# A change to a kernel

A Trainium2 kernel in raw Bass. Each change is traced through the code before it is run; then its result is given, and at the end why.

## The inputs

From the reference program:

~~~python
D_MODEL = 1024
BATCH = 1
SEQ = 128
DEPTH = 2
DEC_BATCH = 1
DEC_SEQ = 512
PAST_LEN = 128
GRID_W = 64
HEAD_DIM = 64
BLOCK = 128
ROPE_THETA = 10000.0
RET_HEADS = 4
RET_WIDTH = RET_HEADS * HEAD_DIM
GQA_HEADS = 4
GQA_KV_HEADS = 2
GQA_WIDTH = GQA_HEADS * HEAD_DIM
SSD_HEADS = 4
SSD_HEAD_DIM = 64
SSD_INNER = SSD_HEADS * SSD_HEAD_DIM
SSD_GROUPS = 2
SSD_STATE = 128
SSD_CONV = 3
SSD_CONV_DIM = SSD_INNER + 2 * SSD_GROUPS * SSD_STATE
SWA_HEADS = 4
SWA_KV_HEADS = 2
SWA_WIDTH = SWA_HEADS * HEAD_DIM
WINDOW = 128
MIX_WIDTH = RET_WIDTH + GQA_WIDTH + SSD_INNER + SWA_WIDTH
D_FF = -(-(8 * D_MODEL) // (3 * 256)) * 256
IN_SPLITS = (RET_WIDTH, RET_WIDTH, RET_WIDTH, RET_WIDTH,
             GQA_WIDTH, GQA_KV_HEADS * HEAD_DIM, GQA_KV_HEADS * HEAD_DIM,
             SSD_INNER, SSD_CONV_DIM, 2 * SSD_HEADS,
             SWA_WIDTH, SWA_KV_HEADS * HEAD_DIM, SWA_KV_HEADS * HEAD_DIM)
IN_WIDTH = sum(IN_SPLITS)
ALPHA = (2.0 * DEPTH) ** 0.25
~~~

The reference program's inputs, by name, type and shape:

~~~text
x_prompt: float32 [1, 128, 1024]
x_sample: float32 [1, 512, 1024]
cache_gqa_k: float32 [1, 2, 128, 2, 64]
cache_gqa_v: float32 [1, 2, 128, 2, 64]
cache_swa_k: float32 [1, 2, 128, 2, 64]
cache_swa_v: float32 [1, 2, 128, 2, 64]
state_ret: float32 [1, 2, 2, 4, 64, 64]
state_ssd: float32 [1, 2, 2, 4, 64, 128]
c: float32 [1, 1024]
c_ctx: float32 [1024]
ada_w: float32 [2, 1024, 6144]
ada_b: float32 [2, 6144]
w_in: float32 [2, 1024, 3080]
ret_decay: float32 [2, 2, 4]
ret_gn_g: float32 [2, 256]
gqa_q_norm: float32 [2, 64]
gqa_k_norm: float32 [2, 64]
ssd_conv_w: float32 [2, 3, 768]
ssd_conv_b: float32 [2, 768]
ssd_dt_bias: float32 [2, 2, 4]
ssd_a_log: float32 [2, 2, 4]
ssd_d: float32 [2, 4]
ssd_norm_g: float32 [2, 256]
swa_sink: float32 [2, 4]
w_out: float32 [2, 1024, 1024]
ln1_g: float32 [2, 1024]
ln1_b: float32 [2, 1024]
w_ffn_in: float32 [2, 1024, 5632]
w_ffn_out: float32 [2, 2816, 1024]
ln2_g: float32 [2, 1024]
ln2_b: float32 [2, 1024]
~~~

## The kernel

This version passes the check below. Parts that the changes do not touch are left out, as marked.

~~~python
from contextlib import ExitStack
import numpy as np
import concourse.bass as bass
from concourse import mybir
F32 = mybir.dt.float32
F32R = mybir.dt.float32r
ACT = mybir.ActivationFunctionType
ALU = mybir.AluOpType
AX = mybir.AxisListType.X
DM, DEPTH, HD, P = 1024, 2, 64, 128
CTX, LAT = 128, 512
TOK = CTX + LAT
NT = TOK // P
LT = LAT // P
CT = LT
KD = DM // P
# ... lines 17 to 22 stand in the diff
NMOD = 6 * DM // P
ALPHA = (2.0 * DEPTH) ** 0.25
SCALE = HD ** -0.5
NEG = -1.0e30
GRID = LAT + 3 * P
IN_SLABS = [("x", [(1792, 2048)], False), ("b", [(2048, 2304)], False), ("c", [(2304, 2560)], False),
            ("z", [(1536, 1792), (2560, 2568)], True), ("wq", [(2568, 2824)], True), ("wkv", [(2824, 3080)], True),
# ... lines 30 to 35 stand in the diff
ADA_GATE = KD // 2
RAW_COLS = KD * 264
GROUPS_BEFORE = [0]
for _, _, _tok in IN_SLABS:
    GROUPS_BEFORE.append(GROUPS_BEFORE[-1] + (NT if _tok else 4))
K_OUT = NIN
# ... lines 42 to 82 left out
def build(nc, x_prompt, x_sample, cache_gqa_k, cache_gqa_v, cache_swa_k, cache_swa_v, state_ret, state_ssd,
# ... lines 84 to 101 left out
    h_hi = fixed("h_hi", KD * TOK, F32R)[:].rearrange("p (k t) -> p k t", k=KD)
    h_lo = fixed("h_lo", KD * TOK, F32R)[:].rearrange("p (k t) -> p k t", k=KD)
# ... lines 104 to 111 left out
    mod = fixed("mod", NMOD * 2)[:].rearrange("p (m c) -> p m c", c=2)
    qk_gain = fixed("qk_gain", 384)
# ... lines 114 to 118 left out
    dec = fixed("dec", 5 * 12)[:].rearrange("p (i n) -> p i n", i=5)
# ... lines 120 to 137 left out
    g_qk = r0("g_qk", NT * 384).rearrange("p (t c) -> p t c", t=NT)
    g_v = r0("g_v", 6 * P).rearrange("p (t c) -> p t c", t=6)
    mix_s = r0("mix_s", NT * 256).rearrange("p (t c) -> p t c", t=NT)
# ... lines 141 to 168 left out
    mix_w = r3("mix_w", NT * 256).rearrange("p (t c) -> p t c", t=NT)
    mix_g = r3("mix_g", NT * 256).rearrange("p (t c) -> p t c", t=NT)
    mix_r = r3("mix_r", NT * 256).rearrange("p (t c) -> p t c", t=NT)
    rqT = r3("rqT", 2 * TOK).rearrange("p (j t) -> p j t", j=2)
    rkT = r3("rkT", 2 * TOK).rearrange("p (j t) -> p j t", j=2)
# ... lines 174 to 177 left out
    qkT = r3("qkT", 3 * 768).rearrange("p (j t) -> p j t", j=3)
    probs = r3("probs", 2 * TOK).rearrange("p (b c) -> p b c", b=2)
    pT = r3("pT", 2 * TOK).rearrange("p (b k q) -> p b k q", b=2, q=P)
# ... lines 181 to 187 stand in the diff
    r4b, _ = region(0)
    rsq = r4b("rsq", NT * 256).rearrange("p (t c) -> p t c", t=NT)
    rstat = r4b("rstat", 4 * 20).rearrange("p (i c) -> p i c", i=4)
    r4c, _ = region(0)
    toep_b = r4c("toep_b", GRID)
# ... lines 193 to 199 left out
    g_st = r7("g_st", 3 * 30).rearrange("p (i c) -> p i c", i=3)
# ... lines 201 to 219 left out
    hmid = r6("hmid", 2 * TOK).rearrange("p (b t) -> p b t", b=2)
# ... lines 221 to 224 left out
    def k_(name):
        lo, hi = CONST_AT[name]
        return cst[:, lo:hi]
    ident, ones, upper, lower = k_("ident"), k_("ones"), k_("upper"), k_("lower")
    ps = ctx.enter_context(nc.psum_tensor("ps", [P, 8 * 512], F32))[:]
    bank = [ps[:, 512 * b:512 * (b + 1)] for b in range(8)]
# ... lines 231 to 250 left out
    fm_turned = sem("fm_turned")
    fm_mid = sem("fm_mid")
    h_ready = sem("h_ready")
    in_done = sem("in_done")
    in_out = sem("in_out")
# ... lines 256 to 280 left out
    skip_ready = sem("skip_ready")
    ssd_gated = sem("ssd_gated")
    rms_act = sem("rms_act")
    mix_ready = sem("mix_ready")
    roped = sem("roped")
    g_normed = sem("g_normed")
    g_rms = sem("g_rms")
# ... lines 288 to 299 left out
    ret_d = sem("ret_dve")
    ret_a = sem("ret_act")
# ... lines 302 to 333 left out
    with nc.Block() as block:
# ... lines 335 to 347 left out
        def _(pe):
            pe.wait_ge(prow_in, 48)
            pe.transpose(bank[5][:, 0:16], crow, ident[0:16, 0:16]).then_inc(params_turned, 1)
# ... lines 351 to 382 left out
    with nc.Block() as block:
        @block.sync
        def _(sp):
# ... lines 386 to 440 left out
            for k in range(NIN):
                if k >= 2:
                    load_in(k)
                if k == 1:
                    sp.wait_ge(x_spilled, 16)
                    sp.wait_ge(h_ready, KD)
                if k == 2:
# ... lines 448 to 455 stand in the diff
            for m in range(KD):
                k = K_OUT + m
                load(k, slab(raw[k % 2], KD, P), out_v[:, bass.ds(l * KD, KD), m * P:(m + 1) * P])
                if m == 1:
                    sp.wait_ge(h_ready, 2 * KD)
                    sp.dma_start(x.rearrange("p t d -> p (t d)"), x_hold).then_inc(x_back, 16)
                    sp.dma_start(ln_gb[:, 0, :], lrow(ln1_g).to_broadcast([P, DM])).then_inc(ln_in[0], 16)
                    sp.dma_start(ln_gb[:, 1, :], lrow(ln1_b).to_broadcast([P, DM])).then_inc(ln_in[0], 16)
# ... lines 464 to 466 left out
            for part, nf in enumerate(FF_PARTS):
# ... lines 468 to 482 left out
                if part == 0:
                    sp.wait_ge(ln_out, NT)
                    sp.dma_start(ln_gb[:, 0, :], lrow(ln2_g).to_broadcast([P, DM])).then_inc(ln_in[1], 16)
                    sp.dma_start(ln_gb[:, 1, :], lrow(ln2_b).to_broadcast([P, DM])).then_inc(ln_in[1], 16)
# ... lines 487 to 517 left out
        def slab_read(eng, k):
            if k < NIN:
                return eng.wait_ge(in_done, GROUPS_BEFORE[k + 1])
# ... lines 521 to 529 left out
        def split_hi(eng, k, i=None, read=None, before=0):
            n, b = slab_size(k), k % 2
            if i is None:
                eng.wait_ge(raw_in[b], raw_count(k))
                if k >= 2:
                    slab_read(eng, k - 2)
            else:
                per_slab = raw_count(k + 2) - raw_count(k)
                eng.wait_ge(raw_in[b], i * (per_slab // 2) + raw_count(k))
                eng.wait_ge(read, i * 2 + before)
            eng.activation(w_hi[b][:, 0:n], raw[b][:, 0:n], ACT.Copy).then_inc(hi_ready, 1)
        def split_lo(eng, k, i=None):
            n, b = slab_size(k), k % 2
            eng.wait_ge(hi_ready, k + 1 if i is None else i + (k + 1))
            eng.tensor_tensor(w_lo[b][:, 0:n], raw[b][:, 0:n], w_hi[b][:, 0:n].bitcast(F32),
                              ALU.subtract).then_inc(lo_ready, 1)
# ... lines 546 to 559 left out
        def _(pe):
            freed = {}
            def take(b, by, value):
                if b in freed:
                    pe.wait_ge(*freed[b])
                freed[b] = (by, value)
# ... lines 566 to 569 left out
            pe.transpose(bank[3][:, 0:72], prow[:], ident[0:72, 0:72]).then_inc(params_turned, 1)
            def modulate(a, quarter, pair=None):
# ... lines 572 to 574 left out
                if quarter == 0:
                    landed = 16 * (a - ADA_IN + 1) if in_ff else 16 * (a // 2 + 1)
                    pe.wait_ge(ada_in[2 if in_ff else a % 2], landed if pair is None else pair * 16 + landed)
# ... lines 578 to 580 left out
                    pe.wait_ge(mod_ready, read if pair is None else pair + read)
# ... lines 582 to 588 left out
            def to_features(n, source):
                for k in range(KD):
                    i = n * KD + k
                    take(4 + k % 2, fm_mid, i + 1)
                    take(6 + k % 2, fm_mid, i + 1)
                    for t in range(LT):
                        pe.transpose(bank[4 + k % 2][:, t * P:(t + 1) * P], source(t, k), ident)
                    pe.transpose(bank[6 + k % 2][:, 0:P], source(CT, k), ident).then_inc(fm_turned, 1)
# ... lines 597 to 599 left out
            pe.wait_ge(h_ready, KD)
# ... lines 601 to 604 left out
            def project(k):
# ... lines 606 to 620 left out
                else:
                    for m in range(2):
                        for n in range(2):
                            take(g % 4, in_out, g + 1)
                            for q in range(KD):
                                cols, mc = slice(n * HALF, (n + 1) * HALF), slice(m * P, (m + 1) * P)
                                last = three(bank[g % 4][:, 0:HALF], wh[:, q, mc], wl[:, q, mc],
                                             h_hi[:, q, cols], h_lo[:, q, cols], q == 0, q == KD - 1)
                            last.then_inc(in_done, 1)
                            g += 1
                            modulate(k, 2 * m + n)
# ... lines 632 to 638 stand in the diff
                take(4 + m, st_ready, m + 1)
                for t in range(LT):
                    last = pe.transpose(bank[4 + m][:, t * P:(t + 1) * P], xbc[:, m, t * P:(t + 1) * P], ident)
                last.then_inc(ssd_turned, 1)
            take(4, st_ready, 5)
            for m in range(4):
                last = pe.transpose(bank[4][:, m * P:(m + 1) * P], xbc[:, m, CON:CON + P], ident)
            last.then_inc(ssd_turned, 1)
            take(5, st_ready, 6)
# ... lines 648 to 675 left out
            for t in range(NT):
# ... lines 677 to 692 left out
                if t < CT:
                    if t == 0:
                        pe.wait_ge(st_ready, 6 + 8)
                    take(3, y_out, t + 1)
# ... lines 697 to 700 left out
                take(4 + t % 2, y_out, t + 1)
                pe.wait_ge(pr_ready, 2 * (t + 1))
                for h in range(4):
                    for r in range(2):
# ... lines 705 to 711 stand in the diff
                for j in range(3):
                    take(4 + j, qk_ready, 4 * kind + j + 1)
                    for t in range(LT):
                        last = pe.transpose(bank[4 + j][:, t * P:(t + 1) * P], qkr[:, t, j * P:(j + 1) * P], ident)
                    last.then_inc(qk_turned, 1)
                take(7, qk_ready, 4 * kind + 4)
                for j in range(3):
                    pe.transpose(bank[7][:, j * P:(j + 1) * P], qkr[:, CT, j * P:(j + 1) * P], ident)
                pe.transpose(bank[7][:, 3 * P:4 * P], ck[kind][:], ident).then_inc(qk_turned, 1)
                pe.wait_ge(qk_ready, 4 * kind + 4)
                def scores(i):
# ... lines 723 to 729 left out
                    wide = key_count(name, t) > 4
# ... lines 731 to 734 left out
                    masked = [(tiles.index(o), m) for o, m in ((t - 1, "before"), (t + 1, "after"))
                              if name == "w" and t != CT and o in tiles]
# ... lines 737 to 771 left out
                for i in range(NI + 1):
                    if i < NI:
                        turn(i)
                    if i + 2 < NI:
# ... lines 776 to 781 stand in the diff
            last.then_inc(ret_k, 1)
            n_rs = 0
            pe.wait_ge(ret_qd, 4)
            for h in range(4):
                j, rows = h // 2, slice((h % 2) * HD, (h % 2 + 1) * HD)
                for kt in range(NT):
                    n_rs += 1
                    b = 5 + n_rs % 2
                    take(b, ret_p, n_rs)
# ... lines 791 to 797 left out
                    if kt == LT - 1:
                        for t in range(LT):
                            if h == 0 and t % 2 == 0:
                                take(t // 2, ret_norm, 1)
# ... lines 802 to 804 left out
                                          start=r == 0, stop=False)
                            for q in range(LT):
                                pe.wait_ge(ret_p, h * NT + q + 1)
# ... lines 808 to 813 stand in the diff
                pe.matmul(bank[2][:, h * HD:(h + 1) * HD], rctx[:, h, :],
                          r_v[:, CT, h * HD:(h + 1) * HD], start=True, stop=True).then_inc(ret_o, 1)
            pe.wait_ge(ret_kd, 2)
            take(7, ret_sto, 1)
            for r in range(2):
                for h in range(4):
                    last = pe.matmul(bank[7][0:HD, (4 * r + h) * HD:(4 * r + h + 1) * HD],
# ... lines 821 to 829 stand in the diff
                    b = j % 2
                    wh, wl = slab(w_hi[b], nk, P), slab(w_lo[b], nk, P)
                    if half == 0:
                        pe.wait_ge(lo_ready, k0 + j + 1 if i is None else i + (k0 + j + 1))
                    cols = slice(half * HALF, (half + 1) * HALF)
                    for q in range(nk):
                        if last_operand and i is None and j == half == 0 and q == nk - 1:
# ... lines 837 to 840 left out
                def turn_back(i, j):
                    ready, free = 2 * (n * KD + j + 1), n * KD + j + START
                    pe.wait_ge(back_ready, ready if i is None else i * 2 + ready)
                    pe.wait_ge(res_added, free if i is None else i + free)
                    for t in range(LT):
                        pe.transpose(bank[4][:, t * P:(t + 1) * P], back[:, j % 2, t * P:(t + 1) * P], ident)
                    pe.transpose(bank[5][:, 0:P], back[:, j % 2, LAT:TOK], ident).then_inc(back_turned, 1)
# ... lines 848 to 868 left out
            pe.wait_ge(h_ready, 3 * KD)
# ... lines 870 to 894 left out
        def _(ac):
            def act(out, in_, func=ACT.Copy, **kw):
                return ac.activation(out, in_, func, **kw)
# ... lines 898 to 918 stand in the diff
                ac.wait_ge(ret_d, 1)
                act(dec[:, 2, :], dec[:, 1, :], ACT.Ln).then_inc(ret_a, 1)
            ac.wait_ge(mod_ready, 1)
            middle(0, 0, KD)
            ac.wait_ge(x_spilled, 16)
            tok_out = {"z": None, "wq": w_qk[:, :, 0:256], "gq": g_qk[:, :, 0:256], "rv": r_v, "rg": r_g}
            def leave(k):
                name, _, tok = IN_SLABS[k]
                g = GROUPS_BEFORE[k]
                if tok:
                    for t in range(NT):
                        b = bank[g % 4]
                        ac.wait_ge(in_done, g + 1)
                        if name == "z":
                            act(z_act[:, t, :], b[:, 0:256], ACT.Silu)
                            last = act(dt_in[:, t * 8:(t + 1) * 8], b[:, 256:264])
                        elif name == "rg":
                            last = act(r_g[:, t, :], b[:, 0:256], ACT.Silu)
                        elif name in ("wkv", "gkv"):
                            qk, v = (w_qk, w_v) if name == "wkv" else (g_qk, g_v)
                            act(qk[:, t, 256:384], b[:, 0:P])
                            last = act(v[:, t, :], b[:, P:256])
                        else:
                            last = act(tok_out[name][:, t, :], b[:, 0:256])
                        last.then_inc(in_out, 1)
                        g += 1
                    return
                for m in range(2):
                    for half in range(2):
                        b = bank[g % 4]
                        ac.wait_ge(in_done, g + 1)
                        if name in ("rq", "rk"):
                            dst = (rqT if name == "rq" else rkT)[:, m, half * HALF:(half + 1) * HALF]
                            last = act(dst, b[:, 0:HALF])
                        else:
                            row = xbc_in[:, 2 * "xbc".index(name) + m, :]
                            if half == 0:
                                last = act(row[:, 1:1 + HALF], b[:, 0:HALF])
                            else:
                                act(row[:, 1 + HALF:1 + LAT], b[:, 0:LAT - HALF])
# ... lines 959 to 965 stand in the diff
                    log_gamma()
                if k == 2:
                    ac.wait_ge(pool_pads, 1)
                    ac.wait_ge(in_out, GROUPS_BEFORE[3])
                    for m in range(6):
                        act(xbc[:, m, 0:CON + P], xbc_in[:, m, 1:CON + P + 1], ACT.Identity,
                            scale=pcol[:, 48 + 6 + m:48 + 7 + m], bias=pcol[:, 66 + m:67 + m]).then_inc(conv_mid, 1)
                if k == 3:
# ... lines 974 to 978 left out
                    act(small[:, 3, :], small[:, 2, :], ACT.Exp, scale=-1.0).then_inc(sp_a, 1)
                if k == 4:
                    ac.wait_ge(sp_d, 2)
                    act(small[:, 5, :], small[:, 4, :], ACT.Ln).then_inc(sp_a, 1)
            ac.wait_ge(decays_dve, 1)
            for n, i in enumerate((10, 11, 12)):
                act(small[:, 13 + n, :], small[:, i, :], ACT.Exp).then_inc(decays_act, 1)
            for n in range(2 * NT):
# ... lines 987 to 989 left out
                act(seg, bank[1 + n % 2], ACT.Exp).then_inc(seg_exp, 1)
                if n == 0:
# ... lines 992 to 1009 stand in the diff
                    n, w = kind * NI + i, key_count("wg"[kind], t) * P
                    ac.wait_ge(nmax_ready, n + 1)
# ... lines 1012 to 1014 left out
                    ac.activation(probs[:, i % 2, 0:w], ps[:, b0:b0 + w], ACT.Exp, scale=SCALE,
                                  bias=rowsum[:, 0, t, h:h + 1],
                                  accum_out=rowsum[:, 1, t, h:h + 1]).then_inc(probs_ready, 1)
                    if kind == 0 and h == 3:
                        ac.wait_ge(sink_sum, t + 1)
                        act(rowsum[:, 3, t, :], rowsum[:, 2, t, :], ACT.Exp).then_inc(sink_exp, 1)
# ... lines 1021 to 1034 left out
            for r in range(2):
                for j in range(2):
                    lg = 8 + 2 * r + j
                    if r == 0:
                        act(rqd[:, r, j, :], k_("row"), ACT.Exp, scale=dec[:, 3, lg:lg + 1]).then_inc(ret_a, 1)
                    else:
                        act(rqd[:, r, j, :], k_("row"), ACT.Exp, scale=dec[:, 4, lg:lg + 1],
                            bias=dec513[:, j:j + 1]).then_inc(ret_a, 1)
            ac.wait_ge(ret_d, 3)
# ... lines 1044 to 1050 stand in the diff
            send(new_ret[0, bass.ds(l, 1)].rearrange("l r h d e -> d (l r h) e"),
                 rst_out[0:HD].rearrange("p (n e) -> p n e", n=8))
            ac.wait_ge(ret_d, 8)
# ... lines 1054 to 1061 stand in the diff
                        if k + 1 < K_ALL:
                            split_hi(ac, k + 1)
                    else:
                        split_hi(ac, k + 1, i, back_done, 2 * (n * KD + j) + START)
                    b = j % 2
                    tile = mod[:, gate + j, :] if i is None else mod[:, bass.ds(i + (gate + j), 1), :]
                    act(gates[:, b:b + 1, :] if i is not None else gates[:, b, :], tile).then_inc(gates_ready, 1)
                    ready = n * KD + j + 1
                    ac.wait_ge(gates_ready, ready if i is None else i + ready)
                    for half in range(2):
                        need = 2 * (n * KD + j) + half + 1
                        ac.wait_ge(back_done, need + START if i is None else i * 2 + (need + START))
                        src = bank[2 * b + half]
# ... lines 1075 to 1088 left out
            def layer_norm(n):
                ac.wait_ge(ln_d, 2 * n + 1)
                act(ln_r[:, 1, :], ln_r[:, 0, :], ACT.Ln).then_inc(ln_a, 1)
                ac.wait_ge(ln_a, 3 * n + 1)
                act(ln_r[:, 1, :], ln_r[:, 1, :], ACT.Exp, scale=-0.5).then_inc(ln_a, 1)
                ac.wait_ge(ln_d, 2 * n + 2)
                for t in range(NT):
                    last = act(x[:, t, :], x[:, t, :], ACT.Identity, scale=ln_r[:, 1, t:t + 1],
                               bias=ln_r[:, 2, t:t + 1])
# ... lines 1098 to 1103 left out
            for part, nf in enumerate(FF_PARTS):
                def one(i, j, k):
# ... lines 1106 to 1110 left out
                    def at_(v):
                        return v if i is None else i * 2 + v
                    for half in range(2):
                        cols = slice(half * HALF, (half + 1) * HALF)
                        ac.wait_ge(gate_done, at_(2 * f + half + 1))
# ... lines 1116 to 1129 left out
        def _(ve):
            steps = [0]
            def step(ins):
                steps[0] += 1
                ins.then_inc(dve_step, 1)
                ve.wait_ge(dve_step, steps[0])
            def tt(out, a, b, op=ALU.mult):
                return ve.tensor_tensor(out, a, b, op)
            def ts(out, a, s1, s2, op0, op1=ALU.bypass):
                return ve.tensor_scalar(out, a, s1, s2, op0, op1)
            def wide(ap, n):
                return ap.unsqueeze(len(ap.shape)).to_broadcast(list(ap.shape) + [n])
            ve.sem_inc(res_added, START)
            ve.sem_inc(act_ready, 2)
            ve.wait_ge(params_turned, 1)
            ve.tensor_copy(pcol[:], bank[3][:, 0:72]).then_inc(params_ready, 1)
            ve.wait_ge(params_ready, 1)
# ... lines 1147 to 1159 stand in the diff
                ve.wait_ge(ret_a, 1)
                ts(dec[:, 1, :], dec[:, 0, :], -1.0, 1.0, ALU.mult, ALU.add).then_inc(ret_d, 1)
                ve.wait_ge(ret_d, 1)
                step(ts(dec[:, 3, :], dec[:, 1, :], -1.0, None, ALU.add))
                step(tt(dec[:, 3, :], dec[:, 3, :], dec[:, 0, :], ALU.add))
                step(ve.reciprocal(dec[:, 4, :], dec[:, 1, :]))
                step(tt(dec[:, 3, :], dec[:, 3, :], dec[:, 4, :]))
                ve.wait_ge(ret_a, 2)
                step(tt(dec[:, 3, :], dec[:, 2, :], dec[:, 3, :], ALU.subtract))
                ts(dec[:, 4, :], dec[:, 3, :], -1.0, None, ALU.mult)
                ts(dec513[:], dec[:, 3, 10:12], LAT + 1.0, None, ALU.mult)
                ts(nsink[:], sink[:], -1.0, None, ALU.mult).then_inc(ret_d, 1)
            def modulated(a):
                m = 2 * KD + 2 * a
                ve.wait_ge(ada_used, a + 1)
# ... lines 1175 to 1181 stand in the diff
                if k == 0:
                    log_gamma()
                if k == 2:
                    ve.wait_ge(pool_pads, 1)
                    for m in range(6):
                        ve.wait_ge(conv_mid, m + 1)
                        acc = xbc[:, m, 0:CON + P]
                        step(ve.scalar_tensor_tensor(acc, xbc_in[:, m, 0:CON + P], pcol[:, 48 + m:49 + m], acc,
                                                     ALU.mult, ALU.add))
                        ve.scalar_tensor_tensor(acc, xbc_in[:, m, 2:CON + P + 2], pcol[:, 60 + m:61 + m], acc,
                                                ALU.mult, ALU.add).then_inc(conv_acc, 1)
                if k == 3:
                    ve.wait_ge(in_out, GROUPS_BEFORE[4])
                    step(tt(z.rearrange("p (t c) -> p t c", c=8), dt_in.rearrange("p (t c) -> p t c", c=8),
                            dt_bias[:].unsqueeze(1).to_broadcast([P, NT, 8]), ALU.add))
                    ve.scalar_tensor_tensor(az, z, -1.0, z, ALU.mult, ALU.max).then_inc(sp_d, 1)
                if k == 4:
                    ve.wait_ge(sp_a, 1)
                    ts(u, t_, 1.0, None, ALU.add).then_inc(sp_d, 1)
                    ve.wait_ge(sp_d, 2)
                if k == 5:
                    step(ts(small[:, 6, :], u, -1.0, None, ALU.add))
                    step(tt(small[:, 6, :], t_, small[:, 6, :], ALU.subtract))
# ... lines 1205 to 1207 left out
                    step(tt(small[:, 6, :], ln_u, small[:, 6, :], ALU.add))
                    step(ve.scalar_tensor_tensor(small[:, 8, :], z, 0.0, small[:, 6, :], ALU.max, ALU.add))
                    ve.scalar_tensor_tensor(small[:, 0, :].rearrange("p (t c) -> p t c", c=8),
# ... lines 1211 to 1217 stand in the diff
                               bank[4 + m].rearrange("p (t c) -> p t c", t=LT)).then_inc(st_ready, 1)
            ve.wait_ge(ssd_turned, 5)
            ve.tensor_copy(xb[:, CT, :], bank[4]).then_inc(st_ready, 1)
# ... lines 1221 to 1230 left out
            tt(small[:, 12, :], small[:, 11, :], small[:, 10, :], ALU.subtract).then_inc(decays_dve, 1)
# ... lines 1232 to 1235 left out
            for r in range(2):
                for t in ([0, 1, 2] if r == 0 else [3, 2, 1]):
# ... lines 1238 to 1242 left out
                    tt(hst[:, r, to, :], hst[:, r, to, :], bank[4 + n % 2][:, 0:256], ALU.add).then_inc(st_ready, 1)
# ... lines 1244 to 1247 left out
            for t in range(NT):
                ve.wait_ge(sc_done, t + 1)
                for r, mask in ((0, upper), (1, lower)):
                    tt(sm[:, r, :].rearrange("p (g q) -> p g q", g=2), bank[0][:, 0:256].rearrange("p (g q) -> p g q", g=2),
                       mask.unsqueeze(1).to_broadcast([P, 2, P])).then_inc(sm_ready, 1)
# ... lines 1253 to 1265 left out
                if t < CT:
                    step(tt(yi.rearrange("p (g d) -> p g d", d=HD), bank[3].rearrange("p (g d) -> p g d", d=HD),
                            wide(small[:, 13, t * 8:(t + 1) * 8], HD)))
                    step(tt(mix_s[:, t, :], yb, yi[:, 0:256], ALU.add))
                    tt(mix_s[:, t, :], mix_s[:, t, :], yi[:, 256:512], ALU.add).then_inc(y_out, 1)
# ... lines 1271 to 1276 stand in the diff
            step(tt(ssq, mix_s, mix_s))
            step(ve.tensor_reduce(small[:, 16, 0:NT], ssq, AX, ALU.add))
            ts(small[:, 16, 0:NT], small[:, 16, 0:NT], 1.0 / 256, 1e-6, ALU.mult, ALU.add).then_inc(ssd_gated, 1)
# ... lines 1280 to 1299 stand in the diff
                    ve.tensor_copy(qkT[:, j, 0:LAT], bank[4 + j]).then_inc(qk_ready, 1)
                ve.wait_ge(qk_turned, 4 * kind + 4)
                ve.tensor_copy(qkT[:, :, LAT:TOK], bank[7][:, 0:3 * P].rearrange("p (j t) -> p j t", j=3))
                ve.tensor_copy(qkT[:, 2, TOK:TOK + P], bank[7][:, 3 * P:4 * P]).then_inc(qk_ready, 1)
                mix = (mix_w, mix_g)[kind]
                def neg_max(i):
# ... lines 1306 to 1311 left out
                    if kind == 0:
                        ts(nm, rowsum[:, 4, t, h:h + 1], -SCALE, nsink[:, h:h + 1], ALU.mult, ALU.min
                           ).then_inc(nmax_ready, 1)
                        if h == 3:
                            ve.wait_ge(nmax_ready, n + 1)
                            tt(rowsum[:, 2, t, :], rowsum[:, 0, t, :], sink[:], ALU.add).then_inc(sink_sum, 1)
                    else:
                        ts(nm, rowsum[:, 4, t, h:h + 1], -SCALE, None, ALU.mult).then_inc(nmax_ready, 1)
# ... lines 1320 to 1343 left out
            tt(kexp, k_("kpos"), dec[:, 3, 0:8]).then_inc(ret_d, 1)
            ve.wait_ge(ret_a, 7)
            ve.wait_ge(ret_k, 1)
# ... lines 1347 to 1360 stand in the diff
                    if h >= 2 and kt == 0:
                        ve.wait_ge(ret_o, 2 * (h - 1))
# ... lines 1363 to 1373 stand in the diff
            ve.tensor_copy(flat, ps[:, 0:NT * 256]).then_inc(ret_norm, 1)
            ve.wait_ge(ret_norm, 1)
            step(ve.tensor_reduce(rstat[:, 0, :], grp, AX, ALU.add))
            step(ts(rstat[:, 0, :], rstat[:, 0, :], 1.0 / HD, None, ALU.mult))
            step(tt(grp, grp, wide(rstat[:, 0, :], HD), ALU.subtract))
            step(tt(rsq, r_o, r_o))
            step(ve.tensor_reduce(rstat[:, 1, :], rsq.rearrange("p t c -> p (t c)").rearrange("p (n d) -> p n d", d=HD),
                                  AX, ALU.add))
            ts(rstat[:, 1, :], rstat[:, 1, :], 1.0 / HD, 1e-5, ALU.mult, ALU.add).then_inc(ret_d, 1)
            ve.wait_ge(ret_a, 13)
# ... lines 1384 to 1390 stand in the diff
                    if i is not None or k + 1 < K_ALL:
                        split_lo(ve, k + 1, i)
                    need = n * KD + j + 1
                    ve.wait_ge(back_turned, need if i is None else i + need)
                    at_ = slice(j * P, (j + 1) * P) if i is None else bass.ds(i * P + j * P, P)
                    lat, con = x[:, 0:LT, at_], x[:, CT, at_]
                    ve.scalar_tensor_tensor(lat, lat, alpha, bank[4].rearrange("p (t c) -> p t c", t=LT),
                                            ALU.mult, ALU.add)
                    ve.scalar_tensor_tensor(con, con, alpha, bank[5][:, 0:P], ALU.mult, ALU.add).then_inc(res_added, 1)
# ... lines 1400 to 1405 left out
            def layer_norm(n, added):
# ... lines 1407 to 1414 left out
                ts(ln_r[:, 0, :], ln_mv[:, :, 1], 1e-5, None, ALU.add).then_inc(ln_d, 1)
# ... lines 1416 to 1423 left out
                for t in range(NT):
                    tt(x[:, t, :], x[:, t, :], ln_gb[:, 1, :], ALU.add).then_inc(ln_out, 1)
# ... lines 1426 to 1430 left out
            for part, nf in enumerate(FF_PARTS):
                def one(i, j, k):
                    split_lo(ve, k + 1, i)
                    f, b = first_ff + j, j % 2
                    def at_(v):
                        return v if i is None else i * 2 + v
                    for half in range(2):
                        cols = slice(half * HALF, (half + 1) * HALF)
                        ve.wait_ge(silu_ready, at_(2 * f + half + 3))
                        ve.wait_ge(up_done, at_(2 * f + half + 1 + START))
                        tt(act_[:, b, cols], sg[:, b, cols], bank[2 + half][:, 0:HALF]).then_inc(act_ready, 1)
                    ve.wait_ge(act_ready, at_(2 * f + 4))
                    hi, lo = ((a[:, j, :] if i is None else a[:, bass.ds(i + j, 1), :].rearrange("p o t -> p (o t)"))
                              for a in (a_hi, a_lo))
                    ts(hi, act_[:, b, :], 1.0, None, ALU.mult).then_inc(ahi_ready, 1)
                    ve.wait_ge(ahi_ready, f + 1 if i is None else i + (f + 1))
                    tt(lo, act_[:, b, :], hi.bitcast(F32), ALU.subtract).then_inc(alo_ready, 1)
                def modulated(pair, m):
                    used = ADA_BESIDE[part] + 1
                    ve.wait_ge(ada_used, pair + used if m is None else m // 2 + used)
                    col = bass.ds(pair * 2, 2) if m is None else slice(m, m + 2)
                    dst = mod[:, 5 * KD:6 * KD, :] if part == 0 else mod_next[:, (0, 0, KD + 2)[part]:2 * KD, :]
                    ts(dst[:, col, :], bank[6][:, 0:4].rearrange("p (m c) -> p m c", c=2), 1.0, None, ALU.mult
                       ).then_inc(mod_ready, 1)
# ... lines 1455 to 1475 left out
        def _(po):
            steps = [0]
            def step(ins):
                steps[0] += 1
                ins.then_inc(pool_step, 1)
                po.wait_ge(pool_step, steps[0])
            def tt(out, a, b, op=ALU.mult):
                return po.tensor_tensor(out, a, b, op)
            def wide(ap, n):
                return ap.unsqueeze(len(ap.shape)).to_broadcast(list(ap.shape) + [n])
# ... lines 1486 to 1488 left out
            po.wait_ge(dt_ready, 1)
            po.wait_ge(conv_acc, 6)
            po.wait_ge(st_ready, 5)
            dt8 = small[:, 8, :].rearrange("p (t c) -> p t c", t=NT)
            x_part = xb[:, :, 0:256].rearrange("p t (h d) -> p t h d", d=HD)
            for r in range(2):
                tt(xdt[:, r].rearrange("p t (h d) -> p t h d", d=HD), x_part,
                   wide(dt8[:, :, 4 * r:4 * r + 4], HD)).then_inc(xdt_ready, 1)
            po.wait_ge(decays_act, 3)
            to_end = small[:, 15, :].rearrange("p (t c) -> p t c", t=NT)
            for r in range(2):
                po.wait_ge(xdt_ready, r + 1)
                if r:
                    po.wait_ge(upd_done, 4)
                tt(xw.rearrange("p t (h d) -> p t h d", d=HD), xdt[:, r].rearrange("p t (h d) -> p t h d", d=HD),
                   wide(to_end[:, :, 4 * r:4 * r + 4], HD)).then_inc(xw_ready, 1)
            n = 0
            for t in range(NT):
                for r, mask in ((0, k_("slower")), (1, k_("supper"))):
                    n += 1
                    if n > 2:
                        po.wait_ge(seg_done, n - 2)
                    tt(dam[:, r, :].rearrange("p (h q) -> p h q", h=4), mask.unsqueeze(1).to_broadcast([P, 4, P]),
                       wide(small[:, 0, t * 8 + r * 4:t * 8 + r * 4 + 4], P)).then_inc(dam_ready, 1)
            po.wait_ge(y_done, NT)
            tt(xdt[:, 0].rearrange("p t (h d) -> p t h d", d=HD), x_part,
               wide(skip_d[:].unsqueeze(1).to_broadcast([P, NT, 4]), HD)).then_inc(skip_ready, 1)
            def rope(kind, qk, out):
                for t in range(NT):
                    if t or kind:
                        po.wait_ge(roped, kind * NT + t)
                    q_in = qk[:, t, 0:256].rearrange("p (g j d) -> p g j d", g=2, j=2)
                    q_out = out[:, t, 0:256].rearrange("p (j g d) -> p g j d", g=2, j=2)
                    if t == CT:
                        po.tensor_copy(q_out, q_in)
                        po.tensor_copy(out[:, t, 256:384], qk[:, t, 256:384]).then_inc(roped, 1)
# ... lines 1525 to 1529 left out
                    for s in range(2):
                        tt(rot[:, :, :, s, :], xin[:, :, :, 1 - s, :],
                           sin[:, :, s, :].unsqueeze(1).to_broadcast([P, 6, 2, HD // 4]))
                    step(tt(rope_b.rearrange("p (h d) -> p h d", h=6), qk[:, t, :].rearrange("p (h d) -> p h d", h=6),
                            cos.unsqueeze(1).to_broadcast([P, 6, HD])))
                    ra = rope_a[:, 0:256].rearrange("p (g j d) -> p g j d", g=2, j=2)
                    rb = rope_b[:, 0:256].rearrange("p (g j d) -> p g j d", g=2, j=2)
# ... lines 1537 to 1543 stand in the diff
            rope(1, g_qk, qkr)
            for n in range(4):
                po.wait_ge(ret_a, 3 + n)
                r, j = n // 2, n % 2
                tt(rqd[:, r, j, :], rqd[:, r, j, :], rqT[:, j, 0:LAT]).then_inc(ret_qd, 1)
# ... lines 1549 to 1574 left out
~~~

## The check

Each version is built for the chip and then run in the instruction-level simulator with its race detector on. The run must end, and the outputs must be finite and agree with the reference within bounds. A version can fail by a data race, a semaphore race, a deadlock, NaN or inf, wrong values, a read of memory that it has not written, or a refusal by the build. The simulator fills memory that was never written with NaN and refuses most reads of bytes that still belong to an earlier tile.

## Change 1, to the kernel above

~~~diff
--- before.py
+++ after.py
@@ -17,6 +17,7 @@
 HALF = TOK // 2
 GRID_W = 64
 THETA = 10000.0
+MIX_ORDER = [2, 3, 4, 5, 6, 7, 0, 1]
 DFF = -(-(8 * DM) // (3 * 256)) * 256
 NFF = DFF // P
 IN_W = 3080
@@ -30,6 +31,7 @@
             ("gq", [(1024, 1280)], True), ("gkv", [(1280, 1536)], True), ("rq", [(0, 256)], False),
             ("rk", [(256, 512)], False), ("rv", [(512, 768)], True), ("rg", [(768, 1024)], True)]
 NIN = len(IN_SLABS)
+BEFORE_SSD = 6
 FF_PARTS = [8, 8, 6]
 ADA_FIRST = KD
 ADA_IN = 3 * KD // 2
@@ -181,7 +183,7 @@
     rowsum = r3("rowsum", 5 * 4 * NT).rearrange("p (i t h) -> p i t h", i=5, h=4)
     r4, at4 = region(after3)
     rqd = r4("rqd", 2 * 2 * LAT).rearrange("p (r j t) -> p r j t", r=2, j=2)
-    toep = r4("toep", GRID)
+    toep = r4("toep", 2 * GRID).rearrange("p (b c) -> p b c", b=2)
     rctx = r4("rctx", 4 * P).rearrange("p (h q) -> p h q", h=4)
     rpT = r4("rpT", 2 * LT * LAT).rearrange("p (b k q) -> p b k q", b=2, k=LT)
     r_o = r4("r_o", NT * 256).rearrange("p (t c) -> p t c", t=NT)
@@ -448,8 +450,8 @@
                     sp.dma_start(hrow.rearrange("p (r g n) -> p r g n", r=2, g=2),
                                  state_ssd[0, bass.ds(l, 1)].rearrange("l r (g h) p n -> (l h p) r g n", g=2)
                                  ).then_inc(ssd_rows, 16)
-                if k == 8:
-                    sp.wait_ge(mix_ready, 1)
+                if k == BEFORE_SSD:
+                    sp.wait_ge(skip_ready, 1)
                 if k >= 1:
                     load_ada(k)
             out_v = w_out.rearrange("l (k p) c -> p (l k) c", p=P)
@@ -632,7 +634,7 @@
             def project_all(ks):
                 for k in ks:
                     project(k)
-            project_all(range(0, 8))
+            project_all(range(BEFORE_SSD))
             pe.wait_ge(conv_out, 4)
             pe.wait_ge(ssd_rows, 16)
             for m in range(4):
@@ -705,7 +707,7 @@
                         last = pe.matmul(bank[4 + t % 2][:, h * HD:(h + 1) * HD], pr[:, r, h * P:(h + 1) * P],
                                          xdt[:, r, t, h * HD:(h + 1) * HD], start=r == 0, stop=r == 1)
                 last.then_inc(y_done, 1)
-            project_all(range(8, NIN))
+            project_all(range(BEFORE_SSD, NIN))
             for kind in range(2):
                 name = "wg"[kind]
                 pe.wait_ge(roped, NT * (kind + 1))
@@ -776,6 +778,16 @@
                         scores(i + 2)
                     if i > 0:
                         values(i - 1)
+            mixes = [mix_r, mix_g, mix_s, mix_w]
+            def mix_turned(*ks):
+                for k in ks:
+                    i = KD + MIX_ORDER.index(k)
+                    take(3, h_ready, i + 1)
+                    take(4, h_ready, i + 1)
+                    for t in range(NT):
+                        last = pe.transpose(ps[:, 3 * 512 + t * P:3 * 512 + (t + 1) * P],
+                                            mixes[k // 2][:, t, (k % 2) * P:(k % 2 + 1) * P], ident)
+                    last.then_inc(fm_turned, 1)
             take(4, ret_kd, 2)
             for j in range(2):
                 last = pe.transpose(bank[4][:, j * P:(j + 1) * P], rkT[:, j, LAT:TOK], ident)
@@ -808,6 +820,10 @@
                                 last = pe.matmul(out, rpT[:, h % 2, q, t * P:(t + 1) * P],
                                                  r_v[:, q, h * HD:(h + 1) * HD], start=False, stop=q == LT - 1)
                         last.then_inc(ret_o, 1)
+                if h:
+                    if h == 1:
+                        pe.wait_ge(mix_ready, 1)
+                    mix_turned(2 * h, 2 * h + 1)
                 if h == 0:
                     take(2, ret_norm, 1)
                 pe.wait_ge(ret_p, (h + 1) * NT)
@@ -821,9 +837,8 @@
                                      kd[:, r, h * HD:(h + 1) * HD], r_v[:, CT, h * HD:(h + 1) * HD],
                                      start=True, stop=True)
             last.then_inc(ret_st, 1)
-            mixes = [mix_r, mix_g, mix_s, mix_w]
             pe.wait_ge(mix_ready, 4)
-            to_features(1, lambda t, k: mixes[k // 2][:, t, (k % 2) * P:(k % 2 + 1) * P])
+            mix_turned(0, 1)
             pe.wait_ge(h_ready, 2 * KD)
             def back_product(n, k0, nk, src_h, src_l, last_operand=None):
                 def group(i, j, half):
@@ -898,21 +913,23 @@
             def send(out, in_):
                 ac.dma_start(out, in_).then_inc(out_sent, 16)
             ac.sem_inc(silu_ready, 2)
-            split_hi(ac, 0)
             def middle(n, shift, scale):
                 for k in range(KD):
                     i, b = n * KD + k, k % 2
                     ac.wait_ge(fm_turned, i + 1)
                     if i >= 2:
                         ac.wait_ge(h_ready, i - 1)
-                    if shift is None:
-                        act(hmid[:, b, 0:LAT], bank[4 + b])
-                        act(hmid[:, b, LAT:TOK], bank[6 + b][:, 0:P]).then_inc(fm_mid, 1)
-                    else:
-                        act(hmid[:, b, 0:LAT], bank[4 + b], ACT.Identity,
-                            scale=mod[:, scale + k, 0:1], bias=mod[:, shift + k, 0:1])
-                        act(hmid[:, b, LAT:TOK], bank[6 + b][:, 0:P], ACT.Identity,
-                            scale=mod[:, scale + k, 1:2], bias=mod[:, shift + k, 1:2]).then_inc(fm_mid, 1)
+                    act(hmid[:, b, 0:LAT], bank[4 + b], ACT.Identity,
+                        scale=mod[:, scale + k, 0:1], bias=mod[:, shift + k, 0:1])
+                    act(hmid[:, b, LAT:TOK], bank[6 + b][:, 0:P], ACT.Identity,
+                        scale=mod[:, scale + k, 1:2], bias=mod[:, shift + k, 1:2]).then_inc(fm_mid, 1)
+                    if n == 0 and k == 3:
+                        split_hi(ac, 0)
+            def to_h(*ks):
+                for k in ks:
+                    i = KD + MIX_ORDER.index(k)
+                    ac.wait_ge(fm_turned, i + 1)
+                    act(h_hi[:, k, :], ps[:, 3 * 512:3 * 512 + TOK]).then_inc(fm_mid, 1)
             def log_gamma():
                 ac.wait_ge(params_in, 16 * PARAM_DMAS)
                 act(dec[:, 0, :], decay[:], ACT.Exp).then_inc(ret_a, 1)
@@ -959,7 +976,7 @@
                                 last = act(row[:, CON + 1:CON + 1 + P], b[:, LAT - HALF:HALF])
                         last.then_inc(in_out, 1)
                         g += 1
-            for k in range(8):
+            for k in range(BEFORE_SSD):
                 split_hi(ac, k + 1)
                 leave(k)
                 if k == 0:
@@ -992,18 +1009,22 @@
                     ac.wait_ge(st_ready, 14)
                     ac.dma_start(new_ssd[0, bass.ds(l, 1)].rearrange("l r (g h) p n -> (l h p) r g n", g=2),
                                  sst_out.rearrange("p (r g n) -> p r g n", r=2, g=2)).then_inc(sst_sent, 16)
+            split_hi(ac, BEFORE_SSD + 1)
+            leave(BEFORE_SSD)
             ac.wait_ge(ssd_gated, 1)
             act(small[:, 17, 0:NT], small[:, 16, 0:NT], ACT.Ln).then_inc(rms_act, 1)
             ac.wait_ge(rms_act, 1)
             act(small[:, 18, 0:NT], small[:, 17, 0:NT], ACT.Exp, scale=-0.5).then_inc(rms_act, 1)
-            ac.wait_ge(mix_ready, 1)
-            for k in range(8, NIN):
+            for k in range(BEFORE_SSD + 1, NIN):
                 split_hi(ac, k + 1)
+                if k == BEFORE_SSD + 2:
+                    ac.wait_ge(mix_ready, 1)
                 leave(k)
-            ac.wait_ge(g_rms, 1)
-            act(g_st[:, 1, :], g_st[:, 0, :], ACT.Ln).then_inc(g_rms, 1)
-            ac.wait_ge(g_rms, 2)
-            act(g_st[:, 2, :], g_st[:, 1, :], ACT.Exp, scale=-0.5).then_inc(g_rms, 1)
+                if k == 9:
+                    ac.wait_ge(g_rms, 1)
+                    act(g_st[:, 1, :], g_st[:, 0, :], ACT.Ln).then_inc(g_rms, 1)
+                    ac.wait_ge(g_rms, 2)
+                    act(g_st[:, 2, :], g_st[:, 1, :], ACT.Exp, scale=-0.5).then_inc(g_rms, 1)
             for kind in range(2):
                 def softmax(i):
                     t, h = items[i]
@@ -1044,7 +1065,8 @@
             act(kexp, kexp, ACT.Exp).then_inc(ret_a, 1)
             for h in range(4):
                 ac.wait_ge(ret_d, 4 + h)
-                act(toep, toep, ACT.Exp).then_inc(ret_a, 1)
+                act(toep[:, h % 2, :], toep[:, h % 2, :], ACT.Exp).then_inc(ret_a, 1)
+            to_h(2, 3, 4, 5, 6, 7)
             ac.wait_ge(ret_st, 1)
             act(rst_out[0:HD], bank[7][0:HD, :]).then_inc(ret_sto, 1)
             ac.wait_ge(ret_sto, 1)
@@ -1054,8 +1076,7 @@
             act(rstat[:, 2, :], rstat[:, 1, :], ACT.Ln).then_inc(ret_a, 1)
             ac.wait_ge(ret_a, 12)
             act(rstat[:, 3, :], rstat[:, 2, :], ACT.Exp, scale=-0.5).then_inc(ret_a, 1)
-            ac.wait_ge(mix_ready, 4)
-            middle(1, None, None)
+            to_h(0, 1)
             def come_back(n, k0, gate):
                 def one(i, j, k):
                     if i is None:
@@ -1147,13 +1168,19 @@
             ts(pcol[:, 8:16], pcol[:, 8:16], 1.0, None, ALU.add)
             step(ts(pcol[:, 32:40], pcol[:, 32:40], 1.0, None, ALU.add))
             tt(mod[:, 0:16, :], mod_next, wide(pcol[:, 0:16], 2), ALU.add).then_inc(mod_ready, 1)
-            split_lo(ve, 0)
             def split_h(n):
                 for k in range(KD):
                     i, b = n * KD + k, k % 2
                     ve.wait_ge(fm_mid, i + 1)
                     step(ve.tensor_copy(h_hi[:, k, :], hmid[:, b, :]))
                     tt(h_lo[:, k, :], hmid[:, b, :], h_hi[:, k, :].bitcast(F32), ALU.subtract).then_inc(h_ready, 1)
+                    if n == 0 and k == 4:
+                        split_lo(ve, 0)
+            def low_part(*ks):
+                for k in ks:
+                    ve.wait_ge(fm_mid, KD + MIX_ORDER.index(k) + 1)
+                    tt(h_lo[:, k, :], ps[:, 3 * 512:3 * 512 + TOK], h_hi[:, k, :].bitcast(F32), ALU.subtract
+                       ).then_inc(h_ready, 1)
             split_h(0)
             ve.wait_ge(x_spilled, 16)
             def log_gamma():
@@ -1175,7 +1202,7 @@
                 tt(mod[:, m:m + 2, :], bank[6][:, 0:4].rearrange("p (m c) -> p m c", c=2),
                    wide(pcol[:, m:m + 2], 2), ALU.add).then_inc(mod_ready, 1)
             z, az, t_, u, ln_u = (small[:, i, :] for i in (1, 2, 3, 4, 5))
-            for k in range(8):
+            for k in range(BEFORE_SSD):
                 if k > 0:
                     modulated(k - 1)
                 split_lo(ve, k + 1)
@@ -1211,7 +1238,7 @@
                                             small[:, 8, :].rearrange("p (t c) -> p t c", c=8), -1.0,
                                             small[:, 9, 0:8].unsqueeze(1).to_broadcast([P, NT, 8]),
                                             ALU.mult, ALU.mult).then_inc(dt_ready, 1)
-            modulated(7)
+            modulated(BEFORE_SSD - 1)
             for m in range(4):
                 ve.wait_ge(ssd_turned, m + 1)
                 ve.tensor_copy(xb[:, 0:LT, m * P:(m + 1) * P],
@@ -1271,6 +1298,7 @@
                 else:
                     ve.tensor_copy(mix_s[:, t, :], yb).then_inc(y_out, 1)
                     ve.wait_ge(y_out, NT)
+            split_lo(ve, BEFORE_SSD + 1)
             ve.wait_ge(skip_ready, 1)
             step(tt(mix_s, mix_s, xdt[:, 0], ALU.add))
             step(tt(mix_s, mix_s, z_act))
@@ -1280,20 +1308,21 @@
             ve.wait_ge(rms_act, 2)
             step(tt(mix_s, mix_s, wide(small[:, 18, 0:NT], 256)))
             tt(mix_s, mix_s, norm_g[:].unsqueeze(1).to_broadcast([P, NT, 256])).then_inc(mix_ready, 1)
-            for k in range(8, NIN):
-                if k > 8:
-                    modulated(k - 1)
+            for k in range(BEFORE_SSD + 1, NIN):
+                modulated(k - 1)
                 split_lo(ve, k + 1)
                 if k == 8:
+                    ve.wait_ge(in_out, GROUPS_BEFORE[8])
                     flat = g_qk.rearrange("p t c -> p (t c)").rearrange("p (n d) -> p n d", d=HD)
                     step(tt(gsq, g_qk, g_qk))
                     step(ve.tensor_reduce(g_st[:, 0, :], gsq.rearrange("p t c -> p (t c)").rearrange(
                         "p (n d) -> p n d", d=HD), AX, ALU.add))
                     ts(g_st[:, 0, :], g_st[:, 0, :], 1.0 / HD, 1e-6, ALU.mult, ALU.add).then_inc(g_rms, 1)
+                if k == 10:
+                    ve.wait_ge(g_rms, 3)
+                    step(tt(flat, flat, wide(g_st[:, 2, :], HD)))
+                    tt(g_qk, g_qk, qk_gain[:].unsqueeze(1).to_broadcast([P, NT, 384])).then_inc(g_normed, 1)
             modulated(NIN - 1)
-            ve.wait_ge(g_rms, 3)
-            step(tt(flat, flat, wide(g_st[:, 2, :], HD)))
-            tt(g_qk, g_qk, qk_gain[:].unsqueeze(1).to_broadcast([P, NT, 384])).then_inc(g_normed, 1)
             for kind in range(2):
                 for j in range(3):
                     ve.wait_ge(qk_turned, 4 * kind + j + 1)
@@ -1347,14 +1376,22 @@
             for r in range(2):
                 ve.scalar_tensor_tensor(heads(kd[:, r, :]), heads(bank[4][:, 0:256]), SCALE,
                                         wide(kexp[:, 4 * r:4 * r + 4], HD), ALU.mult, ALU.mult).then_inc(ret_kd, 1)
+            def distances(h):
+                at_ = toep[:, h % 2, :]
+                if h:
+                    ve.wait_ge(ret_a, 7 + h)
+                ts(at_, k_("dist"), 0.0, dec[:, 3, h:h + 1], ALU.max, ALU.mult)
+                step(ts(toep_b, k_("dist"), 0.0, dec[:, 3, 4 + h:5 + h], ALU.min, ALU.mult))
+                tt(at_, at_, toep_b, ALU.subtract).then_inc(ret_d, 1)
+            distances(0)
             for h in range(4):
                 if h:
                     ve.wait_ge(ret_p, h * NT)
-                ts(toep, k_("dist"), 0.0, dec[:, 3, h:h + 1], ALU.max, ALU.mult)
-                step(ts(toep_b, k_("dist"), 0.0, dec[:, 3, 4 + h:5 + h], ALU.min, ALU.mult))
-                tt(toep, toep, toep_b, ALU.subtract).then_inc(ret_d, 1)
+                if h < 3:
+                    distances(h + 1)
+                gamma = toep[:, h % 2, :]
                 ve.wait_ge(ret_a, 8 + h)
-                step(tt(toep[:, 3 * P:4 * P], toep[:, 3 * P:4 * P], ident, ALU.add))
+                step(tt(gamma[:, 3 * P:4 * P], gamma[:, 3 * P:4 * P], ident, ALU.add))
                 for kt in range(NT):
                     n = h * NT + kt + 1
                     ve.wait_ge(ret_s, n)
@@ -1363,11 +1400,13 @@
                     src = bank[5 + n % 2]
                     if kt < CT:
                         ve.scalar_tensor_tensor(rpT[:, h % 2, kt, :], src, SCALE,
-                                                toep[:, 3 * P - kt * P:3 * P - kt * P + LAT],
+                                                gamma[:, 3 * P - kt * P:3 * P - kt * P + LAT],
                                                 ALU.mult, ALU.mult).then_inc(ret_p, 1)
                     else:
-                        ve.scalar_tensor_tensor(rctx[:, h, :], src[:, 0:P], SCALE, toep[:, 3 * P:4 * P],
+                        ve.scalar_tensor_tensor(rctx[:, h, :], src[:, 0:P], SCALE, gamma[:, 3 * P:4 * P],
                                                 ALU.mult, ALU.mult).then_inc(ret_p, 1)
+                if h:
+                    low_part(2 * h, 2 * h + 1)
             ve.wait_ge(ret_o, 8)
             flat = r_o.rearrange("p t c -> p (t c)")
             grp = flat.rearrange("p (n d) -> p n d", d=HD)
@@ -1384,7 +1423,7 @@
             step(tt(grp, grp, wide(rstat[:, 3, :], HD)))
             step(tt(r_o, r_o, gn_g[:].unsqueeze(1).to_broadcast([P, NT, 256])))
             tt(mix_r, r_o, r_g).then_inc(mix_ready, 3)
-            split_h(1)
+            low_part(0, 1)
             ve.wait_ge(x_back, 16)
             def add_back(n, k0, alpha):
                 def one(i, j, k):
@@ -1537,7 +1576,7 @@
                     tt(q_out, ra, rb, ALU.add)
                     tt(out[:, t, 256:384], rope_a[:, 256:384], rope_b[:, 256:384], ALU.add).then_inc(roped, 1)
             po.wait_ge(mix_ready, 1)
-            po.wait_ge(in_out, GROUPS_BEFORE[8])
+            po.wait_ge(in_out, GROUPS_BEFORE[BEFORE_SSD])
             rope(0, w_qk, qkr)
             po.wait_ge(g_normed, 1)
             po.wait_ge(qk_turned, 4)
~~~

### Trace

1. Hunks, in order.
- `MIX_ORDER` and `BEFORE_SSD = 6` are new constants.
- `toep` grows from GRID = 896 to 2 × 896 columns, split as [P, 2, 896]. This moves `rctx`, `rpT` and `r_o` in region `r4`.
- SP: the gate moves from k == 8 on `mix_ready` to k == 6 on `skip_ready`.
- PE: slabs 6 and 7 are projected after the SSD part. `mix_turned` (banks 3 and 4, `h_ready`, `fm_turned`) replaces `to_features(1, …)`. It runs in the retention loop for h = 1..3, then once for (0, 1).
- ACT: `split_hi(0)` moves into `middle`. `to_h` is new (`fm_turned`, `fm_mid`, `h_hi`). The slab loops are split, the `g_rms` work moves to k == 9, `toep` becomes two slots, and `to_h(2..7)` follows the `toep` loop.
- DVE: `split_lo(0)` moves. `low_part` (`fm_mid`, `h_lo`, `h_ready`) and `distances` (`toep`, `toep_b`, `ret_d`) are new. Slab loops and the g norm move.
- Pool: rope's wait becomes `GROUPS_BEFORE[6]`.

2. Group counts. The slabs are x, b, c, z, wq, wkv, gq, gkv, rq, rk, rv, rg. `GROUPS_BEFORE` is 0, 4, 8, 12, 17, 22, 27, 32, 37, 41, 45, 50, 55. Pool's `rope(0, w_qk, …)` needs wq and wkv, which are complete at 27 = `GROUPS_BEFORE[6]`. That wait is right. The first group after the SSD part is g = 27, bank 3. `take(3, y_out, t + 1)` left (`y_out`, 4) there, and the projection's own `take(g % 4, …)` waits for it.

3. Can the new SP gate lock the slabs? `load_in(6)` precedes `sp.wait_ge(skip_ready, 1)`, and `load_in(7)` follows it. DVE's `split_lo(ve, 7)` waits for `hi_ready` 8, which needs raw slab 7, which needs `skip_ready`. Pool raises that after `po.wait_ge(y_done, NT)`. DVE reaches `split_lo(7)` only after its `y_out` increments, and ACT reaches `split_hi(7)` after its SSD work. No return edge shows. The bodies of `load_in` and `load_ada` are left out, so nothing more is claimed for them.

4. Slabs 6 to 8. ACT runs `split_hi(7)`, `leave(6)`, then waits for `ssd_gated`. PE's `project(6)` has `lo_ready` 7 from DVE's k = 5 trip. DVE raises `ssd_gated` after `split_lo(7)`, then waits for `rms_act` 2, and `mix_ready` becomes 1. ACT's wait for `mix_ready` at k = 8 comes after `split_hi(9)`, so DVE's `split_lo(9)` can run. `leave(7)` runs before that wait, so `ve.wait_ge(in_out, 37)` is met. ACT's wait for `g_rms` 1 at k = 9 is met by DVE's k = 8 trip. DVE's wait for `g_rms` 3 at k = 10 follows the two ACT increments. This closes.

5. `split_hi(0)` on ACT comes at `middle` k = 3. `split_lo(0)` on DVE comes at k = 4 and waits for `hi_ready` 1. DVE at k = 4 first waits for `fm_mid` 5. ACT's k = 4 trip needs `h_ready` 3, which DVE gave at its k = 2 trip. No cycle.

6. `mix_turned` counts. `MIX_ORDER.index` of 2..7 is 0..5 and of 0, 1 is 6, 7, so i runs 8..15. `fm_turned` and `fm_mid` stand at 8 after the first stage. The waits are then 9..16 in issue order on PE, ACT and DVE. Banks 3 and 4 are re-taken on `h_ready` i + 1, which `low_part` raises after its read. Each 128-column transpose stays inside one bank. ACT reads the banks first, and DVE reads after `fm_mid`, so those reads are ordered too. The first take of bank 4 waits for `ret_kd` 2, raised before DVE's h loop.

7. Is `mix_g` complete when PE reads it at h = 1? PE's `ret_p` waits there are met by DVE instructions issued after the attention part. VectorE is strict FIFO by the Trainium skill's tensor engine page, whose queue depth entry says so. The writing lines of `mix_g` are left out, so this rests only on their place in the attention part.

8. `ret_d` counts by hand. DVE `log_gamma` gives 1 (`dec[:, 1, :]`) and 2 (`nsink`). The `kexp` line gives 3, which ACT waits for. `distances(0..3)` give 4, 5, 6, 7. The `rstat` line gives 8, which matches `ac.wait_ge(ret_d, 8)`.

9. `ret_a` counts. `log_gamma` gives 2, the four `rqd` activations reach 6, `kexp` gives 7, and the `toep` exponentials give 8..11. `distances(h)` waits for 7 + h: at h = 2 that is 9, exponentials 0 and 1 done. Slot 0's last reads, of trip 0, are covered by `ve.wait_ge(ret_p, NT)` ahead of `distances(2)`. The slots themselves are sound.

10. Do ACT and DVE interleave? ACT's program is
`for h in range(4): ac.wait_ge(ret_d, 4 + h); act(toep[:, h % 2, :], …)`, and only then `to_h(2, 3, 4, 5, 6, 7)`.
DVE by trips:
- before the loop: `distances(0)`, `ret_d` = 4.
- h = 0: `distances(1)` waits for `ret_a` 8, `ret_d` = 5. The five `ret_p` follow; `if h:` skips `low_part`.
- h = 1: waits for `ret_p` 5, then `distances(2)` after `ret_a` 9, `ret_d` = 6. It waits for `ret_a` 9, processes kt = 0..4 to `ret_p` 10, then calls `low_part(2, 3)`, whose first line is `ve.wait_ge(fm_mid, 9)`.

11. Who raises `fm_mid` to 9? `middle(0, …)` leaves 8. The remaining writer shown is `to_h`, whose first call stands after ACT's whole `toep` loop. ACT has passed `ret_d` 4, 5 and 6 and stands at h = 3 on `ac.wait_ge(ret_d, 7)`. The seventh increment is in `distances(3)`, issued by DVE's trip h = 2 through `if h < 3: distances(h + 1)`. That trip lies behind `low_part(2, 3)` of trip h = 1.

12. Can PE or timing break it? PE's `mix_turned(2, 3)` raises `fm_turned` to 9 and 10 at best, but ACT is not yet waiting for that. `low_part` sits at the indentation of `for kt`, inside `for h`. An in-order stream does not pass a blocked wait. DVE waits for ACT's `fm_mid` 9 and ACT waits for DVE's `ret_d` 7, on every schedule.

13. Other places. `toep` adds 3,584 bytes per partition, but the region sizes are left out, so no total can be formed. `toep_b` is rewritten by each `distances` after its previous reader, on the same engine, with a `ret_a` wait that needs the preceding `ret_d`.

14. Weighing. The slab reordering and the bank 3 and 4 hand-over close. The cycle between `low_part(2, 3)` and the fourth `toep` exponential is certain in the first layer and does not depend on timing. The forecast is a deadlock between VectorE and ScalarE in the retention part; the space question is only a remote alternative.

Verdict before the run: it deadlocks (chance of passing: 3 in 100).

### Result

The version deadlocked.

~~~text
DeadlockException: Deadlock detected!
simulate(): machine quiescent with 15 timeline(s) still parked — deadlock:
  Core 0: DVE waits for ACT, ACT waits for DVE.
  The program has branches, so an instruction said to be still to come may never run.
  Core 0: DVE is stuck at I-7286 (TensorTensor, kernel.py:1158): fm_mid (Sem121) is 8 and must be >=
~~~

## Trying a fix

Step 11 found it: fm_mid stands at 8 because every to_h call follows the whole toep loop, while VectorE's low_part(2, 3) wants 9 before ret_d can reach 7. The message's required count is cut off. The to_h pairs must be issued between the exponentials, in VectorE's order.

~~~diff
--- before.py
+++ after.py
@@ -1067,5 +1067,7 @@
                 ac.wait_ge(ret_d, 4 + h)
                 act(toep[:, h % 2, :], toep[:, h % 2, :], ACT.Exp).then_inc(ret_a, 1)
-            to_h(2, 3, 4, 5, 6, 7)
+                if h >= 2:
+                    to_h(2 * h - 2, 2 * h - 1)
+            to_h(6, 7)
             ac.wait_ge(ret_st, 1)
             act(rst_out[0:HD], bank[7][0:HD, :]).then_inc(ret_sto, 1)
~~~

ScalarE now issues exponential 2, to_h(2, 3), exponential 3, to_h(4, 5), to_h(6, 7). VectorE raises ret_d 7 after low_part(2, 3), and ret_a 10 stands before to_h(2, 3) needs PE, so no edge returns. All counts and the i order 8 to 15 stay, and no space is added. The remaining risk is a fault hidden by the deadlock, in moved regions or left-out lines. Chance of passing: 87 in 100.

The patched version passed the check.

The run confirms that the cycle is gone and shows no fault behind it; the patched version was not run on a chip. The patch cures the fault, and the early turning and both `toep` slots stay. "The `to_h` pairs must be issued between the exponentials" is too strong: only the first pair stands there. The `to_h(4, 5)` call follows the fourth exponential, so it could equally stand after the loop.

## Why change 1 failed

By the code, each engine's stream is in order: a wait cannot be met by an increment that lies behind another engine's wait, when that other wait needs an increment that lies behind the first. Before the change the second `middle` and `split_h` calls came after both retention loops, so the two exchanges never interleaved. A chip would hang too (not run): the Trainium skill's page on debugging hangs lists unsatisfiable semaphore waits as a cause.

The trace in hindsight. The forecast was right, and steps 10 and 11 decided it. Step 12 has a false number: "raises `fm_turned` to 9 and 10 at best". `mix_turned` at i = 8 leaves `take(3, h_ready, 9)` pending. At i = 9 PE waits for it while `h_ready` is 8, so `fm_turned` stops at 9. The cycle is unaffected. The counts in steps 2, 8 and 9 hold on recount. Steps 3, 7 and 13 rest partly on left-out lines. The patched version settles, for the simulator, the doubts over slab gating, `mix_g` and the space taken by the second `toep` slot.

To carry over. When work is added inside one engine's loop and its partner work is placed after another engine's loop, list both streams trip by trip and check that each wait's increment does not lie behind a wait that needs, directly or through other engines, an increment which comes after the wait in question.
